# A change to a kernel

A Trainium2 kernel in Tile. Each change is traced through the code before it is run; then its result is given, and at the end why.

## The inputs

From the reference program:

~~~python
D_MODEL = 1024
BATCH = 1
SEQ = 2048
DEPTH = 1
PLE_DIM = 256
RW_HEADS = 8
RW_HEAD = 64
RW_DIM = RW_HEADS * RW_HEAD
RW_DECAY_LORA = 64
RW_A_LORA = 64
RW_GATE_LORA = 128
RW_GN_EPS = 64e-5
HG_HEADS = 4
HG_EXPAND = 128
HG_HEAD_V = 128
HG_KDIM = HG_HEADS * HG_EXPAND
HG_VDIM = HG_HEADS * HG_HEAD_V
HG_CHUNK = 64
N_BRANCH = 2
C_R = 0
C_K = C_R + RW_DIM
C_V = C_K + RW_DIM
C_WD = C_V + RW_DIM
C_AD = C_WD + RW_DECAY_LORA
C_GD = C_AD + RW_A_LORA
C_RW_END = C_GD + RW_GATE_LORA
C_Q = C_RW_END
C_F = C_Q + HG_KDIM
C_I = C_F + HG_KDIM
C_OG = C_I + HG_VDIM
C_GATE = C_OG + HG_VDIM
N_IN = C_GATE + N_BRANCH * D_MODEL
RW_COLS = C_RW_END
N_GROUPS = 4
EXPERTS_PER_GROUP = 8
N_EXPERTS = N_GROUPS * EXPERTS_PER_GROUP
TOP_K = 2
D_EXPERT = 512
MOE_BLOCK = 128
LN_EPS = 1e-5
RMS_EPS = 1e-6
DEEPNORM_ALPHA = (2 * DEPTH) ** 0.25
DEEPNORM_BETA = (8 * DEPTH) ** -0.25
kernel_name = 'hybrid_rwkv7_hgrn2_hmoe_deepnorm'
_first_inputs = setup_inputs
~~~

The reference program's inputs, by name, type and shape:

~~~text
x: float32 [1, 2048, 1024]
p: float32 [1, 1, 2048, 256]
w_in: float32 [1, 1024, 5888]
rw_mu: float32 [1, 1792]
rw_w0: float32 [1, 512]
rw_w_up: float32 [1, 64, 512]
rw_a0: float32 [1, 512]
rw_a_up: float32 [1, 64, 512]
rw_g_up: float32 [1, 128, 512]
rw_k_k: float32 [1, 512]
rw_k_a: float32 [1, 512]
rw_r_k: float32 [1, 8, 64]
rw_gn_w: float32 [1, 512]
rw_gn_b: float32 [1, 512]
w_a_out: float32 [1, 512, 1024]
hg_lb_logits: float32 [2, 512]
hg_norm_w: float32 [1, 512]
w_b_out: float32 [1, 512, 1024]
w_o: float32 [1, 1024, 1024]
ln1_g: float32 [1, 1024]
ln1_b: float32 [1, 1024]
router_g_w: float32 [1, 1024, 4]
router_g_b: float32 [1, 4]
router_e_w: float32 [1, 1024, 32]
router_e_b: float32 [1, 32]
w1: float32 [1, 32, 1024, 512]
w3: float32 [1, 32, 1024, 512]
w2: float32 [1, 32, 512, 1024]
ln2_g: float32 [1, 1024]
ln2_b: float32 [1, 1024]
w_pe: float32 [1, 256, 1024]
w_pg: float32 [1, 1024, 1024]
~~~

## The kernel

This version passes the check below. Parts that the changes do not touch are left out, as marked.

~~~python
import math
from contextlib import ExitStack, nullcontext
import concourse.bass as bass
import concourse.tile as tile
from concourse import mybir
from concourse.bass import ds
from concourse._compat import with_exitstack
from concourse.masks import make_identity
F32 = mybir.dt.float32
F32R = mybir.dt.float32r
BF16 = mybir.dt.bfloat16
I32 = mybir.dt.int32
U32 = mybir.dt.uint32
U8 = mybir.dt.uint8
AF = mybir.ActivationFunctionType
ALU = mybir.AluOpType
AX = mybir.AxisListType
PSUM = bass.MemoryType.PSUM
DRAM = bass.MemoryType.DRAM
T = 2048
D = 1024
TB = 512
NB = T // TB
KB = D // 128
C0 = math.exp(-0.5)
ALPHA = 2.0 ** 0.25
LN_EPS = 1e-5
RMS_EPS = 1e-6
GN_EPS = 64e-5
NE = 32
DE = 512
TT = T // 128
NS = T + 128
CAPS = (192, 184, 176, 176) + (152,) * 4 + (144,) * 4 + (136,) * 4 + (128,) * 16
MAXOV = 64
NPE = 6
PRT = 6
YG = 6
ORDER = tuple(i // 2 if i % 2 == 0 else 16 + i // 2 for i in range(NE))
@with_exitstack
def hybrid_kernel(ctx, tc, x, p, w_in, rw_mu, rw_w0, rw_w_up, rw_a0, rw_a_up, rw_g_up, rw_k_k, rw_k_a,
# ... lines 42 to 46 left out
    V, S, G, PE = nc.vector, nc.scalar, nc.gpsimd, nc.tensor
    def pools(side="left"):
        st = ExitStack()
        def pool(name, space=None):
            return st.enter_context(tc.tile_pool(name=name, bufs=1, side=side, reuse_waits="tile",
                                                 **({} if space is None else {"space": space})))
        return st, pool
    def split(hi, lo, src, scale=None, pool=False):
        a = S.activation(hi, src, AF.Copy, **({} if scale is None else {"scale": scale}))
        if scale is None:
            v = (G if pool else V).tensor_tensor(lo, src, hi.bitcast(F32), op=ALU.subtract)
        else:
            v = V.scalar_tensor_tensor(lo, src, scale, hi.bitcast(F32), op0=ALU.mult, op1=ALU.subtract)
        return a.ins, v.ins
    def copy(eng, o, i):
        if eng == "S":
            S.activation(o, i, AF.Copy)
        else:
            (V if eng == "V" else G).tensor_copy(o, i)
# ... lines 66 to 80 left out
    def weave(streams):
        for _ in woven(streams):
            pass
    kp = ctx.enter_context(tc.tile_pool(name="kp", bufs=1))
    dr = ctx.enter_context(tc.tile_pool(name="dr", bufs=1, space=DRAM))
    ident = kp.tile([128, 128], F32, name="ident")
    make_identity(nc, ident)
    neghalf = kp.tile([128, 8], F32, name="neghalf")
    V.memset(neghalf, -0.5)
    ya_d, yb_d, gt_d = ([dr.tile([n, 128, TB], F32, name=f"{nm}_d{b}") for b in range(NB)]
# ... lines 91 to 93 left out
    x1_d = dr.tile([T, D], F32, name="x1_d")
    tokbuf = dr.tile([NE * NS, 2], I32, name="tokbuf")
    ybuf = dr.tile([2 * T + 127 * 64 + NS // 8, D], F32, name="ybuf")
    pe_d = dr.tile([T, D], F32, name="pe_d")
    ov_d = dr.tile([MAXOV, 2], I32, name="ov_d")
    def phase_a(pool, lpool):
# ... lines 100 to 104 left out
        GS, GSL = (4, 4, 4, 4), (4, 4, 4, 4)
        WI, WG, WC, WH, WN = 42.0, 12.0, 40.0, 32.0, 32.0
        YO, YG2, YL, YE = 1.6, 1.4, 3.0, 19.0
        UB, TMPB, WB, RW = 6, 4, 3, 1.0
        def ut(name):
            return t2k.tile([128, 512], F32, tag="u", bufs=UB, name=name)
        def tt(name, tag="t"):
            if tag == "t":
                return t2k.tile([128, 512], F32, tag="t", bufs=TMPB, name=name)
            return cl.tile([128, 512], F32, tag="c", bufs=2, name=name)
        def bank(tag, bufs, name):
            return (psl if tag == "ch" else ps).tile([128, 512], F32, tag=tag, bufs=2, name=name)
        wp = pool("wp")
        def x_load(b, i, hf, al=ut):
            xr = al(f"xr{b}_{i}_{hf}")
            t0 = b * TB + 128 * i
            nc.sync.dma_start(xr, x[0, t0:t0 + 128, 512 * hf:512 * hf + 512])
            return xr
        def w_load(ct, u, name):
            raw = wp.tile([128, 4, 128], F32, tag="wraw", bufs=WB, name=f"{name}r{u}")
            nc.sync.dma_start(raw, w_in[0, 512 * u:512 * u + 512, 128 * ct:128 * ct + 128].rearrange("(k q) c -> q k c", q=128))
            return raw
        wpre = []
        def wtile(ct, name):
            res = []
            for u in range(2):
                raw = wpre.pop(0) if wpre else w_load(ct, u, name)
                hi = wp.tile([128, 4, 128], F32R, tag="whi", bufs=WB, name=f"{name}h{u}")
                lo = wp.tile([128, 4, 128], F32R, tag="wlo", bufs=WB, name=f"{name}l{u}")
                split(hi, lo, raw)
                res.append((hi, lo))
            return res
        xp = pool("xp")
        xlast = []
        def load_x(b, xh, xl, tags):
            for hf in range(2):
                xr = [xpre.pop(0) for i in range(TB // 128)]
                for k in range(4):
                    kk = 4 * hf + k
                    pt = bank(tags[kk % len(tags)], 2, f"px{b}_{hf}_{k}")
                    for i in range(TB // 128):
                        PE.transpose(pt[:, 128 * i:128 * i + 128], xr[i][:, k * 128:(k + 1) * 128], ident)
                    for t_, c in ((xh, "h"), (xl, "l")):
                        t_.append(xp.tile([128, TB], F32R, tag=f"x{c}{kk}", name=f"x{c}{b}_{kk}"))
                    xlast[:] = split(xh[kk], xl[kk], pt)
                    yield 0.5
# ... lines 151 to 154 left out
        for _ in range(4):
            next(g)
        wsplit = wtile(12, "w0_12")
        for _ in g:
# ... lines 159 to 162 left out
        def vec(src, n, name):
            t = (cl if name == "gnw" else cp).tile([128, n], F32, name=name)
            nc.sync.dma_start(t, src.rearrange("(a q) -> q a", q=128))
            return t
        mu = vec(rw_mu[0], 14, "mu")
        omu = cp.tile([128, 14], F32, name="omu")
# ... lines 169 to 174 left out
        nkk = cp.tile([128, 4], F32, name="nkkv")
# ... lines 176 to 178 left out
        okah = cp.tile([128, 4], F32, name="okah")
# ... lines 180 to 187 left out
        plb = cp.tile([128, 4], F32, name="plb")
# ... lines 189 to 196 left out
        lb = cp.tile([128, 4], F32, name="lb")
        V.tensor_tensor(lb, lg0, lg1, op=ALU.mult)
        hlb = cp.tile([128, 4], F32, name="hlb")
        V.tensor_scalar(hlb, lb, -0.5, 0.5, op0=ALU.mult, op1=ALU.add)
        nhlb = cp.tile([128, 4], F32, name="nhlb")
        V.tensor_scalar(nhlb, hlb, -1.0, None, op0=ALU.mult)
        V.tensor_tensor(plb, lb, hlb, op=ALU.add)
        wua_h = cp.tile([128, 512], F32R, name="wua_h")
        wua_l = cp.tile([128, 512], F32R, name="wua_l")
        gu_h = cl.tile([128, 512], F32R, name="gu_h")
        gu_l = cl.tile([128, 512], F32R, name="gu_l")
# ... lines 208 to 215 left out
        def zt(shape, name):
            t = (cl if name[:2] in ("Sb", "ST") else rw).tile(shape, F32, name=name)
            G.memset(t, 0.0)
            return t
        carry = zt([128, 14], "carry")
        ev = pool("ev")
        def mm3(o, w, xs, hook=None):
            n = len(w) * 4
            for i in range(n):
                wh, wl = w[i // 4]
                xh, xl = xs[0][i], xs[1][i]
                PE.matmul(o, wh[:, i % 4, :], xh, start=(i == 0), stop=False)
                PE.matmul(o, wh[:, i % 4, :], xl, start=False, stop=False)
                PE.matmul(o, wl[:, i % 4, :], xh, start=False, stop=(i == n - 1))
                if hook is not None:
                    next(hook)
        done = set()
        HAU = [(h, a, u) for h in range(2) for a in range(2) for u in range(2)]
        def rows(half, h):
            return slice(64 * half + 32 * h, 64 * half + 32 * h + 32)
        def turned2(dst, src, g4):
            for h in range(2):
                r = slice(64 * h, 64 * h + 64)
                for u in range(2):
                    i_ = src[r, 4 * g4 + u:4 * g4 + 4:2, :].rearrange("q c (a t) -> q c a t", a=2)
                    yield (dst[r].rearrange("q c (a x t) -> q c a x t", a=2, x=2)[:, u::2, :, h, :],
                           i_[:, :, ::-1, :] if u else i_)
        c3 = lambda t_: t_.rearrange("q (c t) -> q c t", c=8)
        def block(b):
            t0 = b * TB
            bt = {}
            def proj(ct, hook=None):
                w = wtile(ct, f"w{b}_{ct}") if b or ct != 12 else wsplit
                pp = bank("pp", 2, f"pp{b}_{ct}")
                mm3(pp, w, (bt["xh"], bt["xl"]), hook)
                return pp
            def shifted(ct):
                pp = proj(ct)
                m = t2k.tile([128, 520], F32, tag="m", bufs=1, name=f"m{b}_{ct}")
                S.activation(m[:, 1:513], pp, AF.Copy, scale=mu[:, ct:ct + 1])
                G.tensor_copy(m[:, 0:1], carry[:, ct:ct + 1])
                u = ut(f"u{b}_{ct}")
                V.scalar_tensor_tensor(u, pp, omu[:, ct:ct + 1], m[:, 0:512], op0=ALU.mult, op1=ALU.add)
                G.tensor_copy(carry[:, ct:ct + 1], m[:, 512:513])
                return u
            def prep():
                if b == 0:
                    bt["xh"], bt["xl"] = x0
                lh = bt["lh"] = ev.tile([128, 512], F32R, tag="lh", name=f"lh{b}")
                ll = bt["ll"] = ev.tile([128, 512], F32R, tag="ll", name=f"ll{b}")
                gh = bt["gh"] = cl.tile([128, 512], F32R, tag="gh", bufs=2, name=f"gh{b}")
                gl = bt["gl"] = cl.tile([128, 512], F32R, tag="gl", bufs=2, name=f"gl{b}")
# ... lines 268 to 276 left out
            def lora(wh, wl, ah, al, r, hp, name, tag="rw"):
                o = bank(tag, 2, name)
                c = slice(128 * hp, 128 * hp + 128)
                PE.matmul(o, wh[r, c], ah[r], start=True, stop=False)
                PE.matmul(o, wh[r, c], al[r], start=False, stop=False)
                PE.matmul(o, wl[r, c], ah[r], start=False, stop=True)
                return o
            def rstd_bcast(sq, ones, n, eps, opm, name, tag):
# ... lines 285 to 287 left out
                sm = cl.tile([128, 8], F32, tag="sm", bufs=4, name=name + "s")
                V.tensor_scalar(sm, pr[:, 0:8], eps, None, op0=opm)
                rs = cl.tile([128, 8], F32, tag="sm", bufs=4, name=name + "r")
# ... lines 291 to 300 left out
            def s1a(hp, ukv, st):
                n = f"{b}_{hp}"
                r_, k_, v_ = ukv
                RI = RIs[hp % 2]
# ... lines 305 to 319 left out
                wc = cl.tile([128, 8], F32, tag="wc", bufs=3, name="wc" + n)
# ... lines 321 to 346 left out
                bv = cl.tile([128, 512], F32, tag="bv", bufs=3, name="bv" + n)
# ... lines 348 to 351 left out
            def g1(hp, st):
# ... lines 353 to 367 left out
                Lsc = st["L", hp] = dr.tile([4, 8, 32, 32], F32, tag="Lsc", bufs=2, name="Lsc" + n)
# ... lines 369 to 372 left out
            def inv(hp, st):
                n = f"{b}_{hp}"
                Lsc = st["L", hp]
                Msc = dr.tile([4, 8, 32, 32], F32, tag="Msc", bufs=2, name="Msc" + n)
                Lt = ev.tile([128, 32, 32], F32, tag="LX", bufs=1, name="Lt" + n)
# ... lines 378 to 381 left out
                M = ev.tile([128, 8, 32], F32, tag="M", bufs=1, name="M" + n)
# ... lines 383 to 388 left out
                for j in range(30, -1, -1):
                    r0 = j // 4
                    pr = ev.tile([128, 8, 32], F32, tag="pr", bufs=1, name=f"pr{n}_{j}")
# ... lines 392 to 404 left out
            def g2(hp, st):
                n = f"{b}_{hp}"
                at, v_, wc, bv = st[hp]
                RI = RIs[hp % 2]
                st["YH"] = YH = ev.tile([128, 8, 2, 128], F32, tag="YH", bufs=1, name="YH" + n)
                Vb = cl.tile([128, 8, 128], F32, tag="Vb", bufs=2, name="Vb" + n)
# ... lines 411 to 454 left out
            def ops(hp, st):
                n = f"{b}_{hp}"
                wc, bv, Vb = st[hp]
                RI = RIs[hp % 2]
                YH = st["YH"]
                GP = cl.tile([128, 8, 128], F32, tag="GP", bufs=1, name="GP" + n)
                HK = cl.tile([128, 8, 128], F32, tag="HK", bufs=1, name="HK" + n)
# ... lines 462 to 464 left out
                def four(g4, lhs, rhs, name):
                    o = bank("rw", 3, name + n + f"_{g4}")
                    for j in range(4):
                        PE.matmul(o[:, 128 * j:128 * j + 128], lhs(4 * g4 + j), rhs(4 * g4 + j), start=True, stop=True)
                    return o
                gs = (slice(0, 4), slice(4, 8))
                Y = YH[:, :, 0, :]
# ... lines 472 to 495 left out
            def chain(hp, st):
                wc, bv, Vb, GP, HK = st[hp]
                n = f"{b}_{hp}"
                y = cl.tile([128, 512], F32, tag="y", bufs=1, name="y" + n)
# ... lines 500 to 523 left out
            def hgrn(h, hook=None):
                n = f"{b}_{h}"
                ht = lambda name: t2k.tile([128, 512], F32, tag="h", bufs=5, name=name)
                c4 = lambda t_: t_.rearrange("q (c t) -> q c t", c=4)
                def turned(dst, src, *args, **kw):
                    S.activation(c4(dst)[:, 0::2, :], c4(src)[:, 0::2, :], *args, **kw)
                    S.activation(c4(dst)[:, 1::2, :], c4(src)[:, 1::2, ::-1], *args, **kw)
# ... lines 531 to 550 left out
                att = ev.tile([128, 4, 128], F32, tag="att", bufs=1, name="att" + n)
# ... lines 552 to 561 left out
                for lv in range(7):
# ... lines 563 to 569 left out
                    kc = ev.tile([128, 256], F32, tag="kc", bufs=2, name=f"kc{lv}" + n)
# ... lines 571 to 581 left out
                    Tn = ev.tile([128, 256 >> lv % 2], F32, tag=f"T{lv % 2}", bufs=1,
# ... lines 583 to 622 left out
            def gates(js):
                for j in js:
                    pp = proj(30 + j)
                    gt = ev.tile([128, 512], F32, tag="gt", bufs=2, name=f"gt{b}_{j}")
                    S.activation(gt, pp, AF.Tanh, scale=0.5)
                    nc.sync.dma_start(gt_d[b][j], gt)
                    yield 5.2
            def rkv3(hp, us):
                r_ = shifted(hp)
                yield 5.2
                k_ = shifted(4 + hp)
                yield 5.2
                v_ = shifted(8 + hp)
                us[hp] = (r_, k_, v_)
                yield 5.2
            def next_x():
                xpre.extend(x_load(b, i % 4, i // 4, ut if i < 5 else tt) for i in range(8))
                bt["xh"], bt["xl"] = [], []
                return load_x(b, bt["xh"], bt["xl"], ("hg", "pp"))
# ... lines 642 to 646 left out
        def seq(*gens):
            for g in gens:
                yield from g()
        blocks = [block(b) for b in range(nblk)]
        for _ in blocks[0]["prep"]():
            pass
        behind_x.close()
        onesbd = cp.tile([128, 128], F32, name="onesbd")
# ... lines 655 to 657 left out
        ones2 = cp.tile([128, 2], F32, name="ones2")
# ... lines 659 to 661 left out
        ones2n = cl.tile([128, 2], F32, name="ones2n")
        V.tensor_scalar(ones2n, ones2, 1.0 / 64.0, None, op0=ALU.mult)
        ones128 = cp.tile([128, 2], F32, name="ones128")
        V.memset(ones128, 1.0 / 128.0)
        cen = cp.tile([128, 128], F32, name="cen")
        V.scalar_tensor_tensor(cen, onesbd, -1.0 / 64.0, ident, op0=ALU.mult, op1=ALU.add)
        bc0 = cp.tile([128, 1], F32, name="bc0")
        V.memset(bc0, -C0 / 16.0)
        bc1 = cp.tile([128, 1], F32, name="bc1")
        V.memset(bc1, C0 / 16.0)
        strictP = cp.tile([128, 2, 64], F32, name="strictP")
        strictH = cp.tile([128, 2, 2, 64], F32, name="strictH")
        inclP = cp.tile([128, 2, 64], F32, name="inclP")
        inclT = cp.tile([128, 64], F32, name="inclT")
        hsel = cp.tile([128, 2], F32, name="hsel")
# ... lines 677 to 695 left out
        d1 = cp.tile([128, 8, 65], BF16, name="d1")
        V.memset(d1, 0.0)
        V.memset(d1[:, :, 0:1], 1.0)
        hm = cp.tile([128, 7, 128], U8, name="hm")
# ... lines 700 to 710 left out
        wz = rw.tile([128, 8, 65], F32, name="wz")
        wiz = rw.tile([128, 8, 65], F32, name="wiz")
        RIs = [rw.tile([128, 9, 64], F32, name=f"RI{i}") for i in range(2)]
        BKI = rw.tile([128, 8, 192], F32, name="BKI")
# ... lines 715 to 720 left out
        A3 = rw.tile([128, 8, 192], F32, name="A3")
# ... lines 722 to 726 left out
        Lak = rw.tile([128, 8, 128], F32, name="Lak")
        AN = rw.tile([128, 8, 128], F32, name="AN")
        MI = [zt([128, 4, 128], f"MI{a}") for a in range(2)]
        Sbd = zt([128, 128], "Sbd")
        ST = [zt([128, 128], f"ST{hp}") for hp in range(4)]
        HS = [zt([128, 128], f"HS{h}") for h in range(4)]
# ... lines 733 to 735 left out
        for n in range(4 * nblk):
# ... lines 737 to 754 left out
            elif not last:
                N = blocks[n // 4 + 1]
# ... lines 757 to 764 left out
        B = blocks[nblk - 1]
        weave([(B["ops"](3), 9.0), (B["gates"](range(j, 16)), 5.2 * (16 - j) + 0.1)])
        return B["chain"](3)
    def ln_rows(pl, s, n, bufs=2):
        stt = pl.tile([128, 2, 6], F32, tag="lst", bufs=bufs, name="lst" + n)
        for hf in range(2):
            V.bn_stats(stt[:, hf, :], s[:, 512 * hf:512 * hf + 512])
        mv = pl.tile([128, 2], F32, tag="lmv", bufs=bufs, name="lmv" + n)
        V.bn_aggr(mv, stt.rearrange("q a b -> q (a b)"))
        rs = pl.tile([128, 2], F32, tag="lrs", bufs=bufs, name="lrs" + n)
        V.tensor_scalar(rs[:, 1:2], mv[:, 1:2], LN_EPS, None, op0=ALU.add)
        G.tensor_tensor(rs[:, 0:1], rs[:, 1:2], neghalf[:, 0:1], op=ALU.pow)
        V.scalar_tensor_tensor(rs[:, 1:2], mv[:, 0:1], -1.0, rs[:, 0:1], op0=ALU.mult, op1=ALU.mult)
        return rs
    NT = 2
    PADW = 552
    PY, PY2, PW, PW2, PO = (), (), (1, 5, 9, 13), (), (0, 1, 2, 3, 4, 5, 6, 7)
    BT = 128 * NT
    def phase_b1(pool):
        ps = pool("psb1", PSUM)
        mp, wx, yp, bp, w0, w1_ = (pool(n_) for n_ in ("mg", "wabx", "yb", "b1", "wab0", "wab1"))
        wx.tile([128, PADW], F32, name="wpad")
        wab = []
        def load_w(c):
            t = (w0, w1_, wx, wx)[c].tile([128, KB, 256], F32, name=f"wab{c}")
            for u, src in enumerate((w_a_out, w_b_out)):
                nc.sync.dma_start(t[:, 4 * u:4 * u + 4, :],
                                  src[0, :, 256 * c:256 * c + 256].rearrange("(k q) c -> q k c", q=128))
            wab.append(t)
        def outp(b, res):
# ... lines 795 to 798 left out
            for k in range(8):
                src = (ya_d if k < 4 else yb_d)[BT * b // TB][k % 4]
                raw = yp.tile([128, BT], F32, tag="yr", bufs=3, name=f"yr{b}_{k}")
                nc.sync.dma_start(raw, src[:, t0:t0 + BT])
                h = yp.tile([128, BT], F32R, tag="yh", bufs=10, name=f"yh{b}_{k}")
                l = yp.tile([128, BT], F32R, tag="yl", bufs=10, name=f"yl{b}_{k}")
# ... lines 805 to 809 left out
            for d in range(KB):
                n = f"{b}_{d}"
                w = []
                for u in range(2):
                    h = bp.tile([128, 4, 128], F32R, tag="wh", bufs=3, name=f"wh{n}_{u}")
                    l = bp.tile([128, 4, 128], F32R, tag="wl", bufs=3, name=f"wl{n}_{u}")
# ... lines 816 to 818 left out
                gt = bp.tile([128, 2, BT], F32, tag="gt", bufs=3, name="gt" + n)
                nc.sync.dma_start(gt, gt_d[BT * b // TB].rearrange("(u d) q t -> d q u t", u=2)[d][:, :, t0:t0 + BT])
                pp = ps.tile([128, 2, BT], F32, tag="pp", bufs=2, name="pp" + n)
# ... lines 822 to 829 left out
                mh = mp.tile([128, BT], F32R, tag="mh", bufs=11, name="mh" + n)
                ml = mp.tile([128, BT], F32R, tag="ml", bufs=11, name="ml" + n)
# ... lines 832 to 835 left out
    def phase_b2(pool, outp, mg, last):
# ... lines 837 to 840 left out
        rgw = wb.tile([128, KB, 4 + NE], F32, name="rgw")
        rgb = wb.tile([128, 4 + NE], F32, name="rgb")
        g1 = wb.tile([128, D], F32, name="g1")
        b1 = wb.tile([128, D], F32, name="b1")
        woh, wol = [], []
        for k in reversed(range(KB)):
            woh.insert(0, wb.tile([128, D], F32R, name=f"woh{k}"))
            wol.insert(0, wb.tile([128, D], F32R, name=f"wol{k}"))
        with tc.high_priority():
            for k in range(KB):
                raw = sp.tile([128, D], F32, tag="s", bufs=3, name=f"wo{k}")
                nc.sync.dma_start(raw, w_o[0, 128 * k:128 * k + 128, :])
                split(woh[k], wol[k], raw, pool=k in PO)
        zf = bp.tile([128, D], F32, tag="xr", bufs=2, name="zf")
# ... lines 855 to 866 left out
        def small_(shape, name, dt=F32):
            return bp.tile(shape, dt, tag="sm" + name, bufs=1, name="sm" + name)
        def first(d, io, oh, name, small):
            shp = list(d.shape)
            m = shp[-1]
            cand = small(shp, name + "c")
            V.scalar_tensor_tensor(cand, d, 0.0, io[:, None, :].to_broadcast(shp), op0=ALU.is_equal, op1=ALU.mult)
            mi = small(shp[:-1], name + "m")
            V.tensor_reduce(mi, cand, axis=AX.X, op=ALU.min)
            V.tensor_tensor(oh, io[:, None, :].to_broadcast(shp), mi.unsqueeze(2).to_broadcast(shp), op=ALU.is_equal)
        def route(b, lg, i0=0, NT=NT):
# ... lines 878 to 924 left out
            pr = ps.tile([128, NT, 2, NE], F32, tag="lg", bufs=1, name=f"pr{b}_{i0}")
# ... lines 926 to 936 left out
            sl = bp.tile([128, NT, 2], I32, tag=f"sli{NT}", bufs=2, name=f"sli{b}_{i0}")
# ... lines 938 to 946 left out
        def fin(b, mg):
            lg = bp.tile([128, NT, 4 + NE], F32, tag="lgs", bufs=2, name=f"lgs{b}")
            for i in range(NT):
                n = f"{b}_{i}"
                r0 = b * BT + 128 * i
                xr = bp.tile([128, D], F32, tag="xr", bufs=2, name="xr" + n)
                nc.sync.dma_start(xr, x[0, r0:r0 + 128, :])
                s = sp.tile([128, D], F32, tag="s", bufs=3, name="s" + n)
                for hf in range(2):
                    cs = slice(512 * hf, 512 * hf + 512)
                    po = ps.tile([128, 512], F32, tag="po", bufs=2, name=f"po{n}_{hf}")
# ... lines 958 to 965 left out
                    V.scalar_tensor_tensor(s[:, cs], xr[:, cs], ALPHA, po, op0=ALU.mult, op1=ALU.add)
                rs = ln_rows(bp, s, n)
                for cs in ((slice(0, 512), slice(512, D)) if r0 + 128 == T else (slice(0, D),)):
                    S.activation(s[:, cs], s[:, cs], AF.Identity, scale=rs[:, 0:1], bias=rs[:, 1:2])
                    V.tensor_tensor(s[:, cs], s[:, cs], g1[:, cs], op=ALU.mult)
                    V.tensor_tensor(s[:, cs], s[:, cs], b1[:, cs], op=ALU.add)
                nc.sync.dma_start(x1_d[r0:r0 + 128, :], s)
                if "xf" in dbg:
                    nc.sync.dma_start(dbg["xf"][r0:r0 + 128, :], s)
                yield 0.5
                xT = bp.tile([128, KB, 128], F32, tag="xT", bufs=2, name="xT" + n)
                for hf in range(2):
                    pt = ps.tile([128, 4, 128], F32, tag="tr", bufs=2, name=f"tr{n}_{hf}")
                    for k in range(4):
                        c = 128 * (4 * hf + k)
                        PE.transpose(pt[:, k, :], s[:, c:c + 128], ident)
                    S.activation(xT[:, 4 * hf:4 * hf + 4, :], pt, AF.Copy)
                    yield 0.5
                pl = ps.tile([128, 4 + NE], F32, tag="lg", bufs=1, name="pl" + n)
# ... lines 985 to 994 left out
        for b in range(nb):
# ... lines 996 to 999 left out
            else:
                last()
            weave(streams)
            mg = nx
    def pe_setup(hold, tmp):
        pall = {}
        for pl, a, n in ((tmp, NPE, TT - NPE), (hold, 0, NPE)):
            t = pl.tile([128, n, 256], F32, name=f"pall{a}")
# ... lines 1008 to 1010 left out
            if a:
                ws = []
                for k in range(2):
                    raw = tmp.tile([128, D], F32, tag="po", bufs=3, name=f"wper{k}")
                    nc.sync.dma_start(raw, w_pe[0, 128 * k:128 * k + 128, :])
                    ws.append(tuple(hold.tile([128, D], F32R, name=f"wpe{c}{k}") for c in "hl"))
                    split(*ws[k], raw)
        def run(wp_, ps, tiles, tags, keep=None, last=None):
            (ot, ob), (tt, tb), (qt, qb) = tags
            def front(i):
                pt = ps.tile([128, 512], F32, tag=tt, bufs=tb, name=f"pT{i}")
                for k in range(2):
                    PE.transpose(pt[:, 128 * k:128 * k + 128], pall[i][:, 128 * k:128 * k + 128], ident)
                h = wp_.tile([128, 256], F32R, tag="ph", bufs=2, name=f"ph{i}")
                l = wp_.tile([128, 256], F32R, tag="pl", bufs=2, name=f"pl{i}")
                split(h, l, pt[:, 0:256])
                return h, l
            nx = front(tiles[0])
            for i in tiles:
# ... lines 1030 to 1032 left out
                o = wp_.tile([128, D], F32, tag=ot, bufs=ob, name=f"peo{i}")
                for c in range(2):
                    cs = slice(512 * c, 512 * c + 512)
                    pq = ps.tile([128, 512], F32, tag=qt, bufs=qb, name=f"pe{i}_{c}")
                    with tc.issue_after(last[0]) if last else nullcontext():
                        for k, (wh, wl) in enumerate(ws):
                            ks = slice(128 * k, 128 * k + 128)
                            PE.matmul(pq, h[:, ks], wh[:, cs], start=(k == 0), stop=False)
                            PE.matmul(pq, l[:, ks], wh[:, cs], start=False, stop=False)
                            PE.matmul(pq, h[:, ks], wl[:, cs], start=False, stop=(k == 1))
                    a = S.activation(o[:, cs], pq, AF.Copy)
                    if last:
                        last[1] = a.ins
                    yield 1.4
                if keep is None:
                    nc.gpsimd.dma_start(pe_d[128 * i:128 * i + 128, :], o)
                else:
                    keep[i] = o
            if keep is not None:
                hst.close()
        return run
    def plan(pp, ppool):
        ps = ppool("psp", PSUM)
        def sm(shape, name, dt=F32):
            return pp.tile(shape, dt, name="p_" + name)
        E = slice(0, NE)
# ... lines 1059 to 1064 left out
        def col(row, name):
            t = sm([NE, NE], name + "t")
            V.tensor_tensor(t, row, id32, op=ALU.mult)
            c = sm([NE, 1], name)
            V.tensor_reduce(c, t, axis=AX.X, op=ALU.add)
            return c
        def dot(a, row, name):
            t = sm([NE, NE], name + "t")
            V.tensor_tensor(t, a, row, op=ALU.mult)
            c = sm([NE, 1], name)
            V.tensor_reduce(c, t, axis=AX.X, op=ALU.add)
            return c
        caprow = sm([NE, NE], "caprow")
        i = 0
        while i < NE:
            j = i
            while j < NE and CAPS[j] == CAPS[i]:
                j += 1
            G.memset(caprow[:, i:j], float(CAPS[i]))
# ... lines 1084 to 1094 left out
        R = sm([NE, NE], "R")
        V.tensor_scalar(R, io32[0:NE], rank, None, op0=ALU.is_equal)
        pr = ps.tile([128, 512], F32, name="p_pr")
        PE.matmul(pr[:, 0:NE], ecol.to_broadcast([NE, 128]), R, start=True, stop=True)
        V.tensor_copy(ordi, pr[:, 0:NE])
        def rest():
# ... lines 1101 to 1137 left out
    def overflow():
        n = nc.values_load(novi[0:1, 0:1], min_val=0, max_val=MAXOV)
        with tc.For_i(0, n, 1) as i:
            st, pl = pools()
            with st:
                ps = pl("pso", PSUM)
                op = pl("op")
                ob = op.tile([1, 2], I32, name="ob")
# ... lines 1146 to 1148 left out
                it = op.tile([128, 2], I32, name="oit")
                nc.sync.dma_start(it, tokbuf[ds(f, 128), :])
                xg = op.tile([128, D], F32, tag="ox", bufs=1, name="oxg")
                G.indirect_dma_start(out=xg, out_offset=None, in_=x1_d,
                                     in_offset=bass.IndirectOffsetOnAxis(ap=it[:, 0:1], axis=0))
                xT = op.tile([128, KB, 128], F32, name="oxT")
                for hf in range(2):
                    pt = ps.tile([128, 4, 128], F32, tag="h", bufs=1, name=f"otr{hf}")
# ... lines 1157 to 1160 left out
                def part(src, k, c, name):
                    wt = op.tile([128, 512], F32, tag="ow", bufs=2, name=f"o{name}_{k}_{c}")
                    nc.sync.dma_start(wt, src[0].rearrange("e (k q) c -> e k q c", q=128)[ds(e, 1)]
                                      .rearrange("a k q c -> (a k) q c")[k][:, 512 * c:512 * c + 512])
                    return wt
                ph = []
                for nm, w in (("w1", w1), ("w3", w3)):
                    o = ps.tile([128, 4, 128], F32, tag="h", bufs=1, name="op" + nm)
# ... lines 1169 to 1174 left out
                t = op.tile([128, 4, 128], F32, name="ot")
# ... lines 1176 to 1178 left out
                y = op.tile([128, D], F32, tag="ox", bufs=1, name="oy")
                py = [ps.tile([128, 512], F32, tag=f"y{c}", bufs=1, name=f"opy{c}") for c in range(2)]
# ... lines 1181 to 1187 left out
    def moe(pool, fill):
        mx = pool("mx")
        mp = pool("mp")
        RAWB, HLB = 15, 6
        w1e, w3e, w2e = (w[0].rearrange("e (k q) c -> e q k c", q=128) for w in (w1, w3, w2))
        def hold(s):
            return CAPS[s], CAPS[s] > 128
        def gather(it, rows, name):
            xg = mx.tile([128, D], F32, tag="xg", bufs=3, name="xg" + name)
            i_ = G.indirect_dma_start(out=xg[0:rows], out_offset=None, in_=x1_d,
                                      in_offset=bass.IndirectOffsetOnAxis(ap=it[0:rows, 0:1], axis=0))
            return xg, it, i_
        def load(names, s, st):
            for nm, src, c in (("w1", w1e, 2), ("w3", w3e, 2), ("w2", w2e, 1)):
                if nm in names:
                    for j in range(4):
                        if (nm, j) in st:
                            continue
                        if len(sts) == 1 and (nm, j) == ("w1", 2):
                            return
                        t = mp.tile([128, c, 1024 // c], F32, tag="raw", bufs=RAWB, name=f"{nm}_{s}_{j}")
                        behind[0] = nc.sync.dma_start(
                            t, src[ds(st["e"], 1)].rearrange("a q k c -> (a q) k c")[:, c * j:c * j + c, :])
                        st[nm, j] = t
        def hl(raw, n):
            h = mp.tile([128, 1024], F32R, tag="hi", bufs=HLB, name="h" + n)
            l = mp.tile([128, 1024], F32R, tag="lo", bufs=HLB, name="l" + n)
            f = raw.rearrange("q k c -> q (k c)")
            lead[0] = split(h, l, f)[0]
            return h, l
        def xpose(s, st, light):
            cap = CAPS[s]
            if light:
                xh = mr.tile([128, KB, 128], F32R, tag="xTh", bufs=2, name=f"xTh{s}")
                xl = mr.tile([128, KB, 128], F32R, tag="xTl", bufs=2, name=f"xTl{s}")
                st["x"] = (xh, xl)
            else:
                xT = mx.tile([128, KB, CAPS[0]], F32, tag="xT", bufs=2, name=f"xT{s}")
                st["x"] = xT
            for hf in range(2):
                pt = ps.tile([128, 4, 128], F32, tag="tr", bufs=2, name=f"tr{s}_{hf}")
# ... lines 1229 to 1237 left out
            if not light:
                rem = cap - 128
                pt = ps.tile([128, 512], F32, tag="tr", bufs=2, name=f"trr{s}")
# ... lines 1241 to 1245 left out
        def silu(h1, h3, t, u, n):
            S.activation(t, h1, AF.Tanh, scale=0.5)
            V.scalar_tensor_tensor(t, t, 1.0, h1, op0=ALU.add, op1=ALU.mult)
            V.scalar_tensor_tensor(u, t, 0.5, h3, op0=ALU.mult, op1=ALU.mult)
        def second(s, st):
# ... lines 1251 to 1257 left out
            for m0, rows, parts in tiles:
                py = [ps.tile([128, 512], F32, tag="y", bufs=2, name=f"py{s}_{m0}_{c}") for c in range(2)]
# ... lines 1260 to 1271 left out
                y = mr.tile([128, D], F32, tag="y", bufs=2, name=f"y{s}_{m0}")
# ... lines 1273 to 1285 left out
        def hid(s):
            return [mr.tile([128, 4, 128], F32R, tag=tg, bufs=2, name=f"{tg}{s}") for tg in ("hTh", "hTl")]
        def light(s, st):
            xh, xl = st["x"]
            ph = []
            for nm in ("w1", "w3"):
                o = ps.tile([128, 512], F32, tag="h", bufs=4, name=f"{nm}p{s}")
# ... lines 1293 to 1302 left out
            t = mr.tile([128, 512], F32, tag="t", bufs=2, name=f"t{s}")
            u = mr.tile([128, 512], F32, tag="u", bufs=2, name=f"u{s}")
            silu(ph[0], ph[1], t, u, s)
            st["u"] = u
        def heavy(s, st):
# ... lines 1308 to 1312 left out
            hr = st["hr"] = mr.tile([128, 4, 128], F32R, tag="hr", bufs=2, name=f"hr{s}")
# ... lines 1314 to 1316 left out
            for nm in ("w1", "w3"):
                ph[nm] = [ps.tile([128, 2, 256], F32, tag="h", bufs=4, name=f"{nm}p{s}_{j}") for j in range(2)]
# ... lines 1319 to 1324 left out
            for j in range(2):
                t = mr.tile([128, 2, 256], F32, tag="t", bufs=2, name=f"t{s}_{j}")[:, :, 0:cap]
                u = mr.tile([128, 2, 256], F32, tag="u", bufs=2, name=f"u{s}_{j}")[:, :, 0:cap]
                silu(ph["w1"][j][:, :, 0:cap], ph["w3"][j][:, :, 0:cap], t, u, f"{s}_{j}")
                js = slice(2 * j, 2 * j + 2)
                split(hh[:, js], hlo[:, js], u[:, :, 0:128])
                split(hr[:, js, 0:rem], hr[:, js, off:off + rem], u[:, :, 128:cap])
        def stage_b(s):
            st = sts[s]
# ... lines 1334 to 1337 left out
            pt = ps.tile([128, 4, 128], F32, tag="tr", bufs=2, name=f"trh{s}")
            for j in range(4):
                PE.transpose(pt[:, j, :], st["u"][:, 128 * j:128 * j + 128], ident)
            st["h"] = hid(s)
            split(*st["h"], pt)
            yield 0.5
            yield from second(s, st)
        sts = {}
        sc = []
        lastmm = [None]
        behind = [None]
        lead = [None, None]
        def front(s):
            st = sts[s] = {}
            with tc.issue_after(behind[0].ins) if behind[0] is not None else nullcontext():
                e = st["e"] = nc.sync.value_load(ordi[0:1, s:s + 1], min_val=0, max_val=NE - 1)
            q = nc.sync
            if lead[1] is not None:
                q = nc.scalar
                with tc.issue_after(lead[1]):
                    e = q.value_load(ordi[0:1, s:s + 1], min_val=0, max_val=NE - 1)
            nt = 1 + (CAPS[s] > 128)
            it = rp.tile([128, 2, 2], I32, tag="it", bufs=4, name=f"it{s}")
# ... lines 1361 to 1364 left out
        def run(*gens):
            weave([(g, c) for g, c in gens])
        def stage_a(s):
            return (heavy(s, sts[s]), 17.5) if CAPS[s] > 128 else (light(s, sts[s]), 10.6)
        def prep(s):
            return (xpose(s, sts[s], CAPS[s] <= 128), 1.5)
# ... lines 1371 to 1380 left out
        for i in range(-1, NE):
            a, b, n = (ORDER[i + d] if 0 <= i + d < NE else None for d in (1, 0, 2))
            if n is not None:
                if n not in sts:
                    front(n)
                load(("w1", "w3"), n, sts[n])
            if a is not None:
                load(("w2",), a, sts[a])
                run(stage_a(a), *([prep(n)] if n is not None else []))
            if b is not None:
                run((stage_b(b), 1.0))
                del sts[b]
        rpool[0].close()
        return lastmm[0]
    def final(pool, lastmm):
        ps = pool("psf", PSUM)
# ... lines 1397 to 1401 left out
        def wload(src, n, name, res):
            raws = []
            def ld(k):
                raws.append(fy.tile([128, D], F32, tag="yg", bufs=YG, name=f"{name}r{k}"))
                nc.sync.dma_start(raws[k], src[128 * k:128 * k + 128, :])
            for k in range(YG):
                ld(k)
            yield
            for k in range(n):
                if k >= YG:
                    ld(k)
                raw = raws[k]
                res.append(tuple(fw.tile([128, D], F32R, name=f"{name}{c}{k}") for c in "hl"))
                split(*res[k], raw)
                yield 1.0
        def trans(src, n, name):
            h = fp.tile([128, n, 128], F32R, tag=f"xh{n}", bufs=2, name=name + "h")
            l = fp.tile([128, n, 128], F32R, tag=f"xl{n}", bufs=2, name=name + "l")
            for hf in range(0, n, 4):
                m = min(4, n - hf)
                pt = ps.tile([128, 4, 128], F32, tag="tr", bufs=2, name=f"{name}t{hf}")
                for k in range(m):
                    c = 128 * (hf + k)
                    PE.transpose(pt[:, k, :], src[:, c:c + 128], ident)
                split(h[:, hf:hf + m, :], l[:, hf:hf + m, :], pt[:, 0:m, :])
            return h, l
        def prod(xT, ws, cs, name, tag):
            o = ps.tile([128, 512], F32, tag=tag, bufs=3, name=name)
            h, l = xT
            for k, (wh, wl) in enumerate(ws):
                PE.matmul(o, h[:, k, :], wh[:, cs], start=(k == 0), stop=False)
                PE.matmul(o, l[:, k, :], wh[:, cs], start=False, stop=False)
                PE.matmul(o, h[:, k, :], wl[:, cs], start=False, stop=(k == len(ws) - 1))
            return o
        def fetch(i, st):
            x1 = st["x1"] = fa.tile([128, D], F32, tag="x1", bufs=2, name=f"x1_{i}")
            nc.sync.dma_start(x1, x1_d[128 * i:128 * i + 128, :])
            S.activation(x1, x1, AF.Copy, scale=ALPHA)
        def head(i, st):
            if "x1" not in st:
                fetch(i, st)
            x1 = st["x1"]
            for k in range(2):
                yg = fy.tile([128, D], F32, tag="yg", bufs=YG, name=f"yg{i}_{k}")
                st["yg"] = nc.sync.dma_start(yg, ybuf[256 * i:256 * i + 256, :].rearrange("(q k) c -> k q c", k=2)[k])
                V.scalar_tensor_tensor(x1, yg, wts[:, i, k:k + 1], x1, op0=ALU.mult, op1=ALU.add)
            yield 1.0
            rs = ln_rows(fp, x1, f"f{i}")
            x2 = st["x2"] = fp.tile([128, D], F32, tag="x2", bufs=4, name=f"x2_{i}")
            for cs in ((slice(0, 512), slice(512, D)) if i == 0 else (slice(0, D),)):
                S.activation(x1[:, cs], x1[:, cs], AF.Identity, scale=rs[:, 0:1], bias=rs[:, 1:2])
                V.tensor_tensor(x1[:, cs], x1[:, cs], g2[:, cs], op=ALU.mult)
                V.tensor_tensor(x2[:, cs], x1[:, cs], b2[:, cs], op=ALU.add)
            yield 1.0
            st["x2T"] = trans(x2, KB, f"x2T{i}")
            yield 1.0
        def tail(i, st):
            o = st["x2"]
            pe = kept.get(i)
            if pe is None:
                pe = fa.tile([128, D], F32, tag="pe", bufs=NPE, name=f"pe{i}")
                nc.sync.dma_start(pe, pe_d[128 * i:128 * i + 128, :])
            for c in range(2):
# ... lines 1465 to 1467 left out
                th = fp.tile([128, 512], F32, tag="th", bufs=2, name=f"th{i}_{c}")
                S.activation(th, pg_, AF.Tanh, scale=0.5)
                V.scalar_tensor_tensor(th, th, 1.0, pe[:, cs], op0=ALU.add, op1=ALU.mult)
                V.scalar_tensor_tensor(o[:, cs], th, 0.5, o[:, cs], op0=ALU.mult, op1=ALU.add)
# ... lines 1472 to 1474 left out
        ws = wload(w_pg[0], KB, "wpg", wpg)
        next(ws)
        st = {}
        fetch(0, st)
        g2 = fw.tile([128, D], F32, name="g2")
        b2 = fw.tile([128, D], F32, name="b2")
        last = [lastmm.ins, None]
        early = fill[0](fa, ps, range(NPE), (("pe", NPE), ("tr", 2), ("b", 3)), kept, last)
        h0 = head(0, st)
        with tc.high_priority():
            next(h0)
        with tc.issue_after(st["yg"].ins):
            nc.sync.dma_start(g2, ln2_g[0:1].to_broadcast([128, D]))
            nc.sync.dma_start(b2, ln2_b[0:1].to_broadcast([128, D]))
        for _ in early:
            with tc.issue_after(last[1]):
                next(ws, None)
        for _ in ws:
            pass
        with tc.high_priority():
            for _ in h0:
                pass
        for i in range(TT):
            nx = {}
# ... lines 1499 to 1504 left out
    ast, apool = pools()
    if "ya_in" not in dbg:
        st, pool = pools("right")
        with st:
            tail = phase_a(pool, apool)
    bst, bpool = pools("right")
# ... lines 1511 to 1516 left out
    mg = []
    weave(([] if tail is None else [(tail, 21.0)]) + [(outp(0, mg), 20.8)])
    ast.close()
    rp = ctx.enter_context(tc.tile_pool(name="rp", bufs=1, reuse_waits="tile"))
    iot = rp.tile([128, 64], F32, name="iot")
    ioi = rp.tile([128, 64], I32, name="ioi")
    G.iota(ioi, pattern=[[1, 64]], base=0, channel_multiplier=0)
    G.tensor_copy(iot, ioi)
    iop = rp.tile([128, 1], F32, name="iop")
    ipi = rp.tile([128, 1], I32, name="ipi")
    G.iota(ipi, pattern=[[1, 1]], base=0, channel_multiplier=1)
    G.tensor_copy(iop, ipi)
    io4 = rp.tile([128, 4], F32, name="io4")
    G.tensor_scalar(io4, iot[:, 0:4], -4.0, None, op0=ALU.add)
    io8 = rp.tile([128, 8], F32, name="io8")
    G.tensor_scalar(io8, iot[:, 0:8], -8.0, None, op0=ALU.add)
    ebase = rp.tile([128, NE], F32, name="ebase")
    G.tensor_scalar(ebase, iot[:, 0:NE], float(NS), None, op0=ALU.mult)
    base = rp.tile([128, NE], F32, name="base")
    G.tensor_copy(base, ebase)
    slt = rp.tile([128, 128], BF16, name="slt")
# ... lines 1538 to 1540 left out
    onesb = rp.tile([128, 128], BF16, name="onesb")
    G.memset(onesb, 1.0)
    tokid = rp.tile([128, TT, 2], I32, name="tokid")
    G.iota(tokid[:, :, 0], pattern=[[128, TT]], base=0, channel_multiplier=1)
    G.iota(tokid[:, :, 1], pattern=[[256, TT]], base=0, channel_multiplier=2)
    tokid1 = rp.tile([128, TT, 2], I32, name="tokid1")
    G.iota(tokid1[:, :, 0], pattern=[[128, TT]], base=0, channel_multiplier=1)
    G.iota(tokid1[:, :, 1], pattern=[[256, TT]], base=1, channel_multiplier=2)
    slot = rp.tile([128, TT, 2], F32, name="slot")
    wts = rp.tile([128, TT, 2], F32, name="wts")
    ordi = rp.tile([128, NE], I32, name="ordi")
    novi = rp.tile([1, 2], I32, name="novi")
    (hst, hpool), (fst, fpool) = pools("right"), pools("right")
    fill = []
    def last():
        bst.close()
        hold = hpool("hold")
        tmp = fpool("pe")
        fill.append(pe_setup(hold, tmp))
        fill.append((tmp, fpool("pspe", PSUM)))
    pst, pool = pools()
    with pst:
        pp = pool("pp")
        st, pool = pools()
        with st:
            phase_b2(pool, outp, mg, last)
        if "eid" in dbg:
            nc.sync.dma_start(dbg["eid"], slot)
            nc.sync.dma_start(dbg["ew"], wts)
        st, ppool = pools("right")
        with st:
            plan(pp, ppool)()
        def run_fill():
            weave([(fill[0](*fill[1], range(NPE, TT), (("po", 3), ("pt", 1), ("pe", 2))), 1.0)])
            fst.close()
# ... lines 1576 to 1578 left out
    st, pool = pools()
    with st:
        final(pool, lastmm)
_INS = ("x", "p", "w_in", "rw_mu", "rw_w0", "rw_w_up", "rw_a0", "rw_a_up", "rw_g_up", "rw_k_k", "rw_k_a", "rw_r_k",
        "rw_gn_w", "rw_gn_b", "w_a_out", "hg_lb_logits", "hg_norm_w", "w_b_out", "w_o", "ln1_g", "ln1_b",
        "router_g_w", "router_g_b", "router_e_w", "router_e_b", "w1", "w3", "w2", "ln2_g", "ln2_b", "w_pe", "w_pg")
def kernel(**inputs):
# ... lines 1586 to 1590 left out
    for name in _INS:
        a = _np.ascontiguousarray(inputs[name])
        arrays[f"in_{name}_dram"] = a
        args.append(nc.dram_tensor(f"in_{name}_dram", a.shape, mybir.dt.from_np(a.dtype), kind="ExternalInput").ap())
    args.append(nc.dram_tensor("out_0_dram", (1, T, D), F32, kind="ExternalOutput").ap())
# ... lines 1596 to 1600 left out
~~~

## The check

Each version is built for the chip and then run in the instruction-level simulator with its race detector on. The run must end, and the outputs must be finite and agree with the reference within bounds. A version can fail by a data race, a semaphore race, a deadlock, NaN or inf, wrong values, a read of memory that it has not written, or a refusal by the build. The simulator fills memory that was never written with NaN and refuses most reads of bytes that still belong to an earlier tile. Tile gives a tile its slot at its first write; tiles of one tag take their slots in the order in which the code first writes them, while other ready work may be reordered; a deadlock over slots is found when the kernel is built. The race detector takes semaphore waits and drains, with what follows from them, as order. Queue order serves between TensorE's matmuls and transposes, except in the row-tile case below; on another engine it does not order a compute instruction's write after an earlier compute instruction's read, whatever the distance. It also counts as data races, when nothing orders them, two engines on one PSUM bank and 32-partition quadrant, reads included; two matmuls from different row tiles of one tiling mode into one bank and quadrant; and two Pool instructions in which different Q7 cores both read or both write the same 16 partitions, the cores being counted from each operand's start partition. A wait on an engine's compute instruction covers its earlier compute instructions. Most reads of SBUF or PSUM bytes last written under another tensor's name are refused, padding included.

## Change 1, to the kernel above

~~~diff
--- before.py
+++ after.py
@@ -1040,7 +1040,8 @@
                             PE.matmul(pq, h[:, ks], wh[:, cs], start=(k == 0), stop=False)
                             PE.matmul(pq, l[:, ks], wh[:, cs], start=False, stop=False)
                             PE.matmul(pq, h[:, ks], wl[:, cs], start=False, stop=(k == 1))
-                    a = S.activation(o[:, cs], pq, AF.Copy)
+                    with tc.issue_after(last[2]) if last and last[2] is not None else nullcontext():
+                        a = S.activation(o[:, cs], pq, AF.Copy)
                     if last:
                         last[1] = a.ins
                     yield 1.4
@@ -1412,7 +1413,7 @@
                     ld(k)
                 raw = raws[k]
                 res.append(tuple(fw.tile([128, D], F32R, name=f"{name}{c}{k}") for c in "hl"))
-                split(*res[k], raw)
+                lo[0] = split(*res[k], raw)[1]
                 yield 1.0
         def trans(src, n, name):
             h = fp.tile([128, n, 128], F32R, tag=f"xh{n}", bufs=2, name=name + "h")
@@ -1449,7 +1450,7 @@
             rs = ln_rows(fp, x1, f"f{i}")
             x2 = st["x2"] = fp.tile([128, D], F32, tag="x2", bufs=4, name=f"x2_{i}")
             for cs in ((slice(0, 512), slice(512, D)) if i == 0 else (slice(0, D),)):
-                S.activation(x1[:, cs], x1[:, cs], AF.Identity, scale=rs[:, 0:1], bias=rs[:, 1:2])
+                st["id"] = S.activation(x1[:, cs], x1[:, cs], AF.Identity, scale=rs[:, 0:1], bias=rs[:, 1:2])
                 V.tensor_tensor(x1[:, cs], x1[:, cs], g2[:, cs], op=ALU.mult)
                 V.tensor_tensor(x2[:, cs], x1[:, cs], b2[:, cs], op=ALU.add)
             yield 1.0
@@ -1472,24 +1473,33 @@
             nc.sync.dma_start(out[0, 128 * i:128 * i + 128, :], o)
             yield 0.1
         wpg = []
+        lo = [None]
         ws = wload(w_pg[0], KB, "wpg", wpg)
         next(ws)
         st = {}
         fetch(0, st)
         g2 = fw.tile([128, D], F32, name="g2")
         b2 = fw.tile([128, D], F32, name="b2")
-        last = [lastmm.ins, None]
+        last = [lastmm.ins, None, None]
         early = fill[0](fa, ps, range(NPE), (("pe", NPE), ("tr", 2), ("b", 3)), kept, last)
         h0 = head(0, st)
+        for i in range(YG + 2):
+            next(early)
+            if i < YG:
+                with tc.issue_after(last[1]):
+                    next(ws)
         with tc.high_priority():
+            with tc.issue_after(lo[0]):
+                next(h0)
             next(h0)
         with tc.issue_after(st["yg"].ins):
             nc.sync.dma_start(g2, ln2_g[0:1].to_broadcast([128, D]))
             nc.sync.dma_start(b2, ln2_b[0:1].to_broadcast([128, D]))
+        last[2] = st["id"].ins
+        with tc.issue_after(last[2]):
+            for _ in ws:
+                pass
         for _ in early:
-            with tc.issue_after(last[1]):
-                next(ws, None)
-        for _ in ws:
             pass
         with tc.high_priority():
             for _ in h0:
~~~

### Trace

1. The hunks in order.
 - `run` in `pe_setup`: the PSUM evacuation `a = S.activation(o[:, cs], pq, AF.Copy)` is traced under `tc.issue_after(last[2])` when that entry is set. It touches PSUM tag `b` and SBUF tag `pe`.
 - `wload`: `lo[0]` keeps the Vector instruction of the latest weight split.
 - `head`: `st["id"]` keeps the normalising Identity activation on `x1`.
 - `final`: `lo = [None]` is added and `last` gains a third entry.
 - `final`: a new loop of `YG + 2` = 8 trips advances `early` and, for six of them, `ws`. Then `h0` is advanced twice instead of once, the first time under `issue_after(lo[0])`.
 - `final`: after the `g2` and `b2` loads, `last[2]` is set, the rest of `ws` runs under it, and then the rest of `early`.

2. Are the new Python names bound in time? `lo` is set before `wload(...)` is called, and the body only stores into `lo[0]`. The first `next(ws)` runs to the bare `yield` after the six `ld(k)`, so it performs no split. `split` returns `a.ins, v.ins`, so index 1 is the Vector instruction, the same kind of value that `issue_after(last[1])` already takes. The other caller, `run_fill`, passes no `last`, so `if last and last[2] is not None` gives `nullcontext()`. The names hold.

3. The new loop by hand. Each tile of `run` yields twice.
 - Trip 0: `next(early)` traces `front(0)`, the six matmuls of `pe0_0` and its activation, and sets `last[1]`. Then `next(ws)` splits k=0.
 - Trip 3: tile 1, c=1 is evacuated, and k=3 is split.
 - Trip 5: tile 2, c=1 is evacuated, k=5 is split, and `lo[0]` is the Vector half of split 5.
 - Trips 6 and 7: tile 3, both halves, with no split.
 NPE is 6, so `early` has 12 yields and four remain. No `StopIteration` arises. `last[2]` is None in all eight trips, so these activations carry no new edge.

4. Can the slots of tag `yg` lock? The order of first writes is `wpgr0`..`wpgr5`, `yg0_0`, `yg0_1`, `wpgr6`, `wpgr7`, with six slots. `yg0_0` needs one slot free, likely that of `wpgr0`, so both halves of split 0; `yg0_1` needs a second one, likely that of split 1. `wpgr6` and `wpgr7` can take the slots of `wpgr2` and `wpgr3`. Splits 0 to 5 now precede the head in the code, and their ACT halves follow `early` activations that wait only on TensorE. The edge to `lo[0]` holds the head's two Vector adds behind split 5, which waits on nothing from the head. There is no cycle among these.

5. The edge to the Identity activation: could it lock the `early` stream? That activation needs `rs`, hence the statistics on `x1`, hence the gathered `yg` rows. None of these needs a peo tile past the eighth yield or `wpgr6`. The four later evacuations waiting behind it merely hold `b` banks, whose next users are later matmuls. The `pe` tag has NPE = 6 buffers for the six tiles of `early`. The printed lines show no closed loop.

6. What does the second `next(h0)` trace? The body of `head` up to the first `yield 1.0` contains the `x1` fetch test, the two `yg` DMAs, and the adds. That is the first `next(h0)`. The second runs from `rs = ln_rows(fp, x1, f"f{i}")` through the loop
 `V.tensor_tensor(x1[:, cs], x1[:, cs], g2[:, cs], op=ALU.mult)`
 `V.tensor_tensor(x2[:, cs], x1[:, cs], b2[:, cs], op=ALU.add)`
 to the next `yield 1.0`. With i = 0, `cs` takes (0, 512) and (512, 1024), so all 1024 columns of `g2` and of `b2` are read, on 128 partitions.

7. Who writes `g2` and `b2` before that? `g2 = fw.tile(...)` and `b2 = fw.tile(...)` only name the tiles. The writes are `nc.sync.dma_start(g2, ln2_g[0:1].to_broadcast([128, D]))` and its `b2` twin, and they stand below the `high_priority` block. Between the tile calls and the second `next(h0)` the code runs `fill[0](...)`, `head(0, st)` creation, `next(early)`, `next(ws)` and the first `next(h0)`. Some lines of `run` are left out there, but `g2` and `b2` are locals of `final`, which `pe_setup` is not passed. Before the change, only one `next(h0)` preceded the DMAs, and the reads were traced by `for _ in h0` after them.

8. Does Tile's tracking repair the order? Dependencies come from access history in the order traced. With the read traced first, the later DMA becomes a write after a read: it must wait for the multiply, not the multiply for it. Nor does `issue_after(st["yg"].ins)` help; it only places the two loads behind the gather on the sync queue. So on every schedule that respects the trace, the four Vector instructions see `g2` and `b2` before any DMA has filled them. `fw` lies in SBUF of the last phase, whose bytes may hold earlier pools' data or nothing at all. The former is a read of bytes last written under another tensor's name, refused; the latter is a read of memory that it has not written.

9. Could another class be met first? A slot is given at the first write, so a read earlier than that may also be caught by the builder, as a refusal or as an unplaceable instruction; the printed text does not settle that. The remaining new read, `st["id"].ins`, is set by then, since the Identity activation is traced in the same segment.

10. Space: no tile is added, and tags and buffer counts are unchanged.

11. Weighing. The slot order and the new edges close. The certain fault is the layer-norm gain and bias of tile 0 being consumed before their loads, independent of timing. The forecast is a read of memory not yet written under that tile's name, ahead of a builder refusal, a build deadlock or a plain NaN report.

Verdict before the run: it reads memory that it has not written, or goes out of bounds (chance of passing: 3 in 100).

### Result

The version read memory that it had not written, or went out of bounds.

~~~text
RuntimeError: Attempt to read data for sbuf tensor g2_30858 (id: 5112) accessed memory that's potentially conflicting with
  - rgw_18153 (line 841, id: 2796)
  - g1_18155 (line 843, id: 2798)
  - xT1_23955 (line 1226, id: 3909)
  - xT3_24849 (line 1226, 
~~~

## Trying a fix

Steps 7 and 8 found it. `g2_30858` is `g2`; its bytes last belonged to `rgw`, `g1` (lines 841, 843), `xT1` and `xT3` (line 1226); the message is cut there. Both loads, of `g2` and `b2`, must be traced between the two `next(h0)`, after `st["yg"]` exists.

~~~diff
--- before.py
+++ after.py
@@ -1492,8 +1492,9 @@
             with tc.issue_after(lo[0]):
                 next(h0)
-            next(h0)
         with tc.issue_after(st["yg"].ins):
             nc.sync.dma_start(g2, ln2_g[0:1].to_broadcast([128, D]))
             nc.sync.dma_start(b2, ln2_b[0:1].to_broadcast([128, D]))
+        with tc.high_priority():
+            next(h0)
         last[2] = st["id"].ins
         with tc.issue_after(last[2]):
~~~

The multiplies and adds of tile 0 now follow the `g2` and `b2` loads in the trace and wait for them, while the second head segment keeps its high priority and still precedes `last[2]`. No tile or count changes, and the failing version already passed the build. The new waits run from Vector to two loads that need only the gather issued first, so no cycle shows. What remains is a fault in left-out lines that the first one hid. Chance of passing: 89 in 100.

The patched version passed the check.

The run confirms that tracing both loads before the second `next(h0)` cures the fault; the patched version was not run on a chip. Both printed edits work as one move, and no part of the change is given up. "must be traced between" is too strong: only the kept edge on `st["yg"]` asks for that place. "need only the gather issued first" is false: the loads also wait for earlier users of their bytes.

## Why change 1 failed

Tile orders a read only after writes traced before it, by its access history; a load traced later can only be held behind the read. `g2 = fw.tile(...)` writes nothing. Before the change, a single `next(h0)` preceded the loads, and the reads came in `for _ in h0` after them.

A chip would be harmed too (not run): by the code, tile 0 would be scaled and shifted by whatever the slots held.

The trace in hindsight. The forecast was right. Step 7 decided it, with steps 6 and 8. Recounted: `YG + 2` = 8 trips, two yields for each of NPE = 6 tiles, so 12 in all and four left; these hold. Step 8 left open whether the bytes would be another tile's or unwritten; the message settles the first for `g2`. Step 9's doubt about a refusal in the build is settled as well: the reported error is the read check. `b2` does not appear in the printed part of the message. Steps 3 to 5 lean partly on the left-out lines of `run`; a deadlock over slots is found when the kernel is built, and both the failing and the patched version were built, so steps 4 and 5 were right that the slots do not lock. "wait only on TensorE" in step 4 is too strong: an evacuation also writes a `pe` tile and so waits for any earlier user of that tile's bytes.

To carry over. When a generator is advanced further ahead of other traced code, list the tiles its newly advanced segment reads and check that the write or load that fills each one is already traced, because Tile orders a read only after writes traced before it.
